# A change to a kernel

A Trainium2 kernel in Tile. Each change is traced through the code before it is run; then its result is given, and at the end why.

## The inputs

From the reference program:

~~~python
D_MODEL = 2048
BATCH = 1
SEQ = 256
DEPTH = 2
D_ATTN = D_MODEL
D_SSM = D_MODEL
D_MIX = D_ATTN + D_SSM
HEAD_DIM = 128
N_HEADS_ATTN = D_ATTN // HEAD_DIM
N_KV_GROUPS = 2
HEADS_PER_GROUP = N_HEADS_ATTN // N_KV_GROUPS
KV_WIDTH = N_KV_GROUPS * HEAD_DIM
CMP_BLOCK = 32
CMP_STRIDE = 16
CMP_RATIO = CMP_BLOCK // CMP_STRIDE
CMP_HIDDEN = 256
SLC_BLOCK = 64
N_SELECT = 16
WINDOW = 512
Q_BLOCK = 128
ROPE_THETA = 10000.0
NEG_INF = -1e30
SEL_FORCED = 1e4
SSM_HEAD_DIM = 64
N_HEADS_SSM = D_SSM // SSM_HEAD_DIM
N_SSM_GROUPS = 8
SSM_HEADS_PER_GROUP = N_HEADS_SSM // N_SSM_GROUPS
D_STATE = 128
CONV_WIDTH = 4
CONV_DIM = D_SSM + 2 * N_SSM_GROUPS * D_STATE
SSD_CHUNK = 256
PROJ_WIDTHS = (D_ATTN, KV_WIDTH, KV_WIDTH, KV_WIDTH, KV_WIDTH, KV_WIDTH, KV_WIDTH,
               3 * N_HEADS_ATTN, D_ATTN, CONV_DIM, N_HEADS_SSM, D_SSM)
D_PROJ = sum(PROJ_WIDTHS)
POS_OFFSET_MAX = 4096
kernel_name = "hymba_nsa_mamba2_hybrid"
_first_inputs = setup_inputs
~~~

The reference program's inputs, by name, type and shape:

~~~text
x: float32 [1, 256, 2048]
positions: int32 [1, 256]
norm_w: float32 [2, 2048]
w_in: float32 [2, 2048, 11856]
cmp_pe_k: float32 [2, 32, 128]
cmp_w1_k: float32 [2, 32, 128, 256]
cmp_w2_k: float32 [2, 256, 128]
cmp_pe_v: float32 [2, 32, 128]
cmp_w1_v: float32 [2, 32, 128, 256]
cmp_w2_v: float32 [2, 256, 128]
conv_w: float32 [2, 4, 4096]
conv_b: float32 [2, 4096]
dt_bias: float32 [2, 32]
a_log: float32 [2, 32]
d_skip: float32 [2, 32]
norm_attn_w: float32 [2, 2048]
norm_ssm_w: float32 [2, 2048]
w_out: float32 [2, 4096, 2048]
final_norm_w: float32 [2048]
~~~

## The kernel

This version passes the check below. Lines that stand in the diff are not repeated here, as marked.

~~~python
from contextlib import ExitStack
import numpy as np
import concourse.bacc as bacc
import concourse.bass as bass
import concourse.tile as tile
from concourse import mybir
from concourse._compat import with_exitstack
from concourse.bass_utils import run_bass_kernel_spmd
F32 = mybir.dt.float32
F32R = mybir.dt.float32r
I32 = mybir.dt.int32
AF = mybir.ActivationFunctionType
OP = mybir.AluOpType
SEQ, DM, DEPTH = 256, 2048, 2
NK = DM // 128
EPS = 1e-6
# ... lines 17 to 35 stand in the diff
def items():
    out = []
    n = 0
    for kind, i in coltiles():
        for hf in range(2):
            out.append(("p", kind, i, hf))
# ... lines 42 to 61 stand in the diff
    cnt = [0]
    def sb(shape, tag, dt=F32, bufs=1):
        cnt[0] += 1
        return pp.tile(shape, dt, tag=tag, name=f"{tag}_{cnt[0]}", bufs=bufs)
    def pst(tag, shape=(128, 512), bufs=1):
        cnt[0] += 1
        return qq.tile(list(shape), F32, tag=tag, name=f"p{tag}_{cnt[0]}", bufs=bufs)
    def act(out, in_, f=AF.Copy, **kw):
        ACT.activation(out, in_, f, **kw)
    def tt(out, a, b, op):
        DVE.tensor_tensor(out, a, b, op=op)
    def stt(out, a, s, b, op0, op1):
        DVE.scalar_tensor_tensor(out, a, s, b, op0=op0, op1=op1)
    def f(ap):
        return ap.bitcast(F32)
    def lo(out, full, hi):
        tt(out, full, f(hi), OP.subtract)
    def mm(out, lhsT, rhs, start, stop):
        PE.matmul(out, lhsT, rhs, start=start, stop=stop, skip_group_check=True)
    def mm3(out, ah, al, bh, bl, start, stop):
        mm(out, ah, bh, start, False)
        mm(out, ah, bl, False, False)
# ... lines 84 to 90 stand in the diff
            d = state["dma"]
            if d >= NR and (d - NR) not in consumed:
                return
# ... lines 94 to 111 stand in the diff
    nc.gpsimd.dma_start(cst, con)
    prm = sb([128, NP_], "par")
    nc.gpsimd.dma_start(prm, par[0])
    for c in range(1, 4):
        nc.gpsimd.dma_start(xT[:, 4 * c:4 * c + 4], xin[:, 4 * c:4 * c + 4])
    attn = sb([128, NK, SEQ], "att")
    reg = attn.rearrange("p a b -> p (a b)")
    posi = reg[:, 0:256].bitcast(I32)
    nc.gpsimd.dma_start(posi, bass.AP(tensor=pos.tensor, offset=pos.offset, ap=[[0, 128], [1, SEQ]]))
    pump_dma()
    ident = cst[:, C_ID:C_ID + 128]
    mk3 = cst[:, C_MK:C_MK + 384]
    ones = cst[:, C_MK + 128:C_MK + 256]
    tri = cst[:, C_MK:C_MK + 128]
    m2 = cst[:, C_M2:C_M2 + 256].rearrange("p (a b) -> p a b", a=2)
    cm = cst[:, C_CM:C_CM + 32].rearrange("p (a b) -> p a b", a=2)
    rv = cst[:, C_RV:C_RV + 1]
    i4 = cst[:, C_I4:C_I4 + 32]
    eps = sb([128, 1], "eps")
    DVE.memset(eps, EPS)
    sq = [None]
    cosT = sb([128, SEQ], "cos")
    sinT = sb([128, SEQ], "sin")
    def rope_tables():
        ang, n, r = (reg[:, 256 * j:256 * j + 256] for j in (1, 2, 3))
        DVE.tensor_copy(ang, posi)
        DVE.tensor_scalar(ang, ang, cst[:, C_IF:C_IF + 1], None, op0=OP.mult)
        MG = 12582912.0
        DVE.tensor_scalar(n, ang, float(np.float32(1 / (2 * np.pi))), MG, op0=OP.mult, op1=OP.add)
        DVE.tensor_scalar(n, n, -MG, None, op0=OP.add)
        rest = 2 * np.pi
        parts = []
        for bits in (7, 12, 12, 24):
            e = np.floor(np.log2(abs(rest)))
            q = 2.0 ** (e - bits + 1)
            c = np.round(rest / q) * q if bits < 24 else float(np.float32(rest))
            parts.append(float(c))
            rest -= c
        src = ang
        for c in parts:
            stt(r, n, -c, src, OP.mult, OP.add)
            src = r
        PI = float(np.nextafter(np.float32(np.pi), np.float32(0)))
        DVE.tensor_scalar(r, r, PI, -PI, op0=OP.min, op1=OP.max)
        act(sinT, r, AF.Sin)
        act(ang, r, AF.Sin, scale=0.5)
        tt(ang, ang, ang, OP.mult)
        DVE.tensor_scalar(cosT, ang, -2.0, 1.0, op0=OP.mult, op1=OP.add)
        DVE.tensor_scalar(sinT, sinT, cst[:, C_SG:C_SG + 1], None, op0=OP.mult)
    eR = sb([64, 32], "eR", F32R)
    act(eR, cst[0:64, C_E:C_E + 32])
# ... lines 163 to 176 stand in the diff
        mm(ps[:, :256], ones, sq_ap, True, True)
        yield
        v = sb([128, 256], "nv")
        y0 = sb([128, 256], "ny")
        act(v, ps[:, :256], AF.Identity, scale=1.0 / n, bias=eps)
# ... lines 182 to 191 stand in the diff
        if first:
# ... lines 193 to 206 stand in the diff
        for s in list(sides):
            try:
                next(s)
            except StopIteration:
                sides.remove(s)
    def after(fn):
        pending.append(fn)
    def evac(ps, dst):
# ... lines 215 to 228 stand in the diff
            for k in range(NK):
                sumsq(xT[:, k], k == 0)
# ... lines 231 to 244 stand in the diff
            ps = pst("t", bufs=2).rearrange("p (a b) -> p a b", a=4)
            for b in range(2):
                PE.transpose(ps[:, b, :], G[:, b * 128:b * 128 + 128], ident)
            yield
            W = [sb([128, 2, 32], f"gw{i}") for i in range(4)]
            x, e, z, q = W
            ea = sb([128, 32], "gea")
            tt(x, ps[:, 0:2, 64:96], prm[:, None, P_DTB:P_DTB + 32].to_broadcast([128, 2, 32]), OP.add)
            act(gates, ps[:, 0:2, 0:48], AF.Exp, scale=-1.0)
            stt(e, x, -1.0, x, OP.mult, OP.max)
            act(e, e, AF.Exp, scale=-1.0)
            act(ea, prm[:, P_AL:P_AL + 32], AF.Exp)
            yield
            DVE.tensor_scalar(gates, gates, 1.0, None, op0=OP.add)
            DVE.reciprocal(gates, gates)
            gv = gates.rearrange("p a (h b) -> p a h b", b=3)
            DVE.tensor_scalar(gv[:, 0, :, 0], gv[:, 0, :, 0], rv, None, op0=OP.mult)
            yield
            DVE.tensor_scalar(z, e, 2.0, None, op0=OP.add)
            DVE.reciprocal(z, z)
            tt(z, z, e, OP.mult)
            tt(e, z, z, OP.mult)
            DVE.tensor_scalar(q, e, 1.0 / 15, None, op0=OP.mult)
            for k in (13, 11, 9, 7, 5, 3):
                stt(q, q, 1.0 / k, e, OP.add, OP.mult)
            stt(q, q, 1.0, z, OP.add, OP.mult)
            DVE.tensor_scalar(q, q, 2.0, None, op0=OP.mult)
            stt(dts, x, 0.0, q, OP.max, OP.add)
            stt(z, dts, -1.0, ea[:, None, :].to_broadcast([128, 2, 32]), OP.mult, OP.mult)
            yield
            ps = pst("t", bufs=2)
            mm(ps[0:32, 0:256], z[:, 0, :], mk3[:, 0:256], True, False)
# ... lines 277 to 282 stand in the diff
            yield
            ps = pst("t", bufs=2)
            for b in range(2):
                PE.transpose(ps[:, b * 32:b * 32 + 32], cT[:, b * 128:b * 128 + 128], ident[0:32, 0:32])
            yield
# ... lines 288 to 299 stand in the diff
            mm(cb[:, 0:256], Bm[:, 0:128], Cm, True, True)
            mm(cb[:, 256:384], Bm[:, 128:256], Cm[:, 128:256], True, True)
            px = pst("t", bufs=2).rearrange("p (b c) -> p b c", b=2)
            for b in range(2):
                for c in range(2):
                    PE.transpose(px[:, b, c * 128:c * 128 + 128], CV[:, 2 + c, b * 128:b * 128 + 128], ident)
            yield
            cbm = reg[:, 1536:1920]
            tt(cbm, cb[:, :384], mk3, OP.mult)
            xdt = reg[:, 2048:2560].rearrange("p (b h c) -> p b h c", b=2, h=4)
            tt(xdt, px.rearrange("p b (h c) -> p b h c", h=4),
               dts[:, :, 4 * g:4 * g + 4, None].to_broadcast([128, 2, 4, 64]), OP.mult)
# ... lines 312 to 328 stand in the diff
                for j in range(2):
                    mm(py[64 * j:64 * j + 64, c], xdt[:, 0, 2 * c + j], E[:, 2 * c + j, 0:256], True, False)
                for j in range(2):
                    mm(py[64 * j:64 * j + 64, c, 128:256], xdt[:, 1, 2 * c + j], E[:, 2 * c + j, 256:384],
                       False, True)
            yield
            a = reg[:, 2560:3072].rearrange("p (c l) -> p c l", c=2)
            for c in range(2):
# ... lines 337 to 353 stand in the diff
                for r in range(2):
                    n = 16 - r
                    tt(U[:, r * 16:r * 16 + 16, g, 0:n], v[:, :, r:16],
                       pe[:, r * 16:r * 16 + 16, None].to_broadcast([128, 16, n]), OP.add)
        def cmp_side(kv, acc):
            s = sb([128, 256], "hv", bufs=2)
            act(s, acc[:, :256])
            yield
            ps = pst("t", bufs=2)
            for b in range(2):
                mm(ps[:, b * 32:b * 32 + 32], s[:, b * 128:b * 128 + 128], i4, True, True)
            yield
# ... lines 366 to 419 stand in the diff
            nm = sb([128, 2, 2, 3], "nm", bufs=2)
            sm = sb([128, 2, 2, 3], "sm", bufs=2)
# ... lines 422 to 432 stand in the diff
                return [s[:, 0:128], s[:, 128:256], s[:, 256:272],
                        s[:, 272:528].rearrange("p (a b) -> p a b", a=2),
                        s[:, 528:784].rearrange("p (a b) -> p a b", a=2), s[:, 784:800]]
            def ttr(o, i, m, acc):
                DVE.tensor_tensor_reduce(out=o, in0=i, in1=m, op0=OP.add, op1=OP.min, scale=SC,
                                         scalar=3e38, accum_out=acc)
            def masked(hh, s0, s1):
                v = views(hh)
                ins = [(s0[:, 0:128], m2[:, 1]), (s0[:, 128:256], m2[:, 1]), (s0[:, 256:272], cm[:, 0]),
                       (s1[:, :, 0:128], m2), (s1[:, :, 128:256], m2), (s1[:, 0, 256:272], cm[:, 1])]
                for j, (i, m) in enumerate(ins):
                    ttr(v[j], i, m, nm[:, hh, j // 3, j % 3:j % 3 + 1])
            def expo(hh):
                v = views(hh)
# ... lines 447 to 452 stand in the diff
            yield
            s = scores(1)
            expo(0)
            yield
            masked(1, *s)
            yield
            expo(1)
            yield
            DVE.reciprocal(sm, sm)
            gp = gates.rearrange("p a (h b) -> p h a b", b=3)[:, 2 * p:2 * p + 2]
            perm = (1, 2, 0)
            for j in range(3):
                tt(sm[:, :, :, j], sm[:, :, :, j], gp[:, :, :, perm[j]], OP.mult)
            w = S[:, :, 0:256].rearrange("p h (k c) -> p h k c", k=2)
            tt(w, w, sm[:, :, 0, 0:2, None].to_broadcast([128, 2, 2, 128]), OP.mult)
            w = S[:, :, 272:784].rearrange("p h (k c) -> p h k c", k=2)
            tt(w, w, sm[:, :, 1, 0:2, None].to_broadcast([128, 2, 2, 256]), OP.mult)
            for t, o in ((0, 256), (1, 784)):
                w = S[:, :, o:o + 16]
                tt(w, w, sm[:, :, t, 2:3].to_broadcast([128, 2, 16]), OP.mult)
            yield
            PH = sb([128, 1536], "B", F32R, bufs=2)
            PL = sb([128, 1536], "B", F32R, bufs=2)
            pts = []
            for k in range(2):
                pt = pst("t", bufs=2)
                for hh in range(2):
                    PE.transpose(pt[:, hh * 256:hh * 256 + 128], S[:, hh, 128 * k:128 * k + 128], ident)
                    PE.transpose(pt[:, hh * 256 + 128:hh * 256 + 256],
                                 S[:, hh, 272 + 256 * k:272 + 256 * k + 128], ident)
# ... lines 483 to 492 stand in the diff
                    PE.transpose(pt[:, k * 256 + hh * 128:k * 256 + hh * 128 + 128],
                                 S[:, hh, 400 + 256 * k:528 + 256 * k], ident)
            pk = pst("t", bufs=2)
            for hh in range(2):
                for t, o in ((0, 256), (1, 784)):
                    PE.transpose(pk[0:16, hh * 256 + 128 * t:hh * 256 + 128 * t + 128],
                                 S[:, hh, o:o + 16], ident)
# ... lines 500 to 509 stand in the diff
                vv = V[g][k]
# ... lines 511 to 516 stand in the diff
                vv = V[g][k]
                c = slice(1024 + 256 * k, 1280 + 256 * k)
                hv = PH[:, c].rearrange("p (h q) -> p h q", h=2)
                lv = PL[:, c].rearrange("p (h q) -> p h q", h=2)
# ... lines 521 to 527 stand in the diff
                POOL.tensor_tensor(sq[0], za[:, 0:256], za[:, 256:512], op=OP.add)
            else:
                for j in range(2):
                    POOL.tensor_tensor(sq[0], sq[0], za[:, 256 * j:256 * j + 256], op=OP.add)
            if p == 7:
# ... lines 533 to 546 stand in the diff
                evac(ps, G)
                sides.append(gd_side(G))
            elif kind in ("C", "B", "x"):
                g = i // 2 if kind == "x" else i
                if kind == "C":
                    if g % 2:
                        t = reg[:, 0:1536]
                    else:
                        t = sb([128, 1600], "A")[:, 0:1536]
                    C["CV"] = t.rearrange("p (a b) -> p a b", a=6)
                U = sb([128, 256], "hv", bufs=2)
                evac(ps, U)
                ct = {"C": 24 + i, "B": 16 + i, "x": i}[kind]
                s = {"C": 0, "B": 1, "x": 2 + i % 2}[kind]
                conv(U, C["CV"][:, s], ct)
            elif kind == "z":
                evac(ps, C["CV"][:, 4 + i % 2])
                if i % 2:
# ... lines 565 to 596 stand in the diff
            done = None
            if it[0] == "w":
                kv, j = it[1], it[2]
                if j == 0:
                    C["acc"] = pst("b2", (128, 1024)) if kv == 0 else pst("b1")
                acc = C["acc"]
                U = C["U", kv].rearrange("p r g n -> p r (g n)")
                rw = raw[i].rearrange("p (r c) -> p r c", r=4)
                for m in range(4):
                    mm(acc[32 * m:32 * m + 32, 0:256], U[:, 4 * j + m], rw[:, m], j == 0, j == 7)
                consumed.add(i)
# ... lines 608 to 622 stand in the diff
            wh = hi_t[i].rearrange("p (k c) -> p k c", k=8)
            wl = lo_t[i].rearrange("p (k c) -> p k c", k=8)
# ... lines 625 to 637 stand in the diff
                else:
                    def fin(d=it[1], mode=it[3], ps=ps):
                        tt(xT[:, d], xT[:, d], ps[:, 0:256], OP.add)
                        tt(xT[:, d], xT[:, d], ps[:, 256:512], OP.add)
                        if mode:
                            sumsq(xT[:, d], d == 0)
                    after(fin)
        for fn in pending:
            fn()
        pending[:] = []
        while sides:
            tick()
        if L + 1 < DEPTH:
            prm_old = prm
            prm = sb([128, NP_], "par")
            nc.gpsimd.dma_start(prm, par[L + 1])
    res = []
    for _ in rms(sq[0], DM, res):
        pass
    out = attn
    for k in range(NK):
        stt(out[:, k], xT[:, k], prm[:, P_FN + k:P_FN + k + 1], res[0], OP.mult, OP.mult)
        if k % 4 == 3:
            nc.sync.dma_start(y[:, k - 3:k + 1], out[:, k - 3:k + 1])
def constants():
    c = np.zeros((128, NC_), np.float32)
    i = np.arange(128)
    tri = (i[:, None] <= i[None, :]).astype(np.float32)
    c[:, C_ID:C_ID + 128] = np.eye(128)
    c[:, C_MK:C_MK + 128] = tri
    c[:, C_MK + 128:C_MK + 256] = 1.0
    c[:, C_MK + 256:C_MK + 384] = tri
    c[:, C_M2 + 128:C_M2 + 256] = np.where(i[None, :] <= i[:, None], 0.0, NEG)
    for b in range(2):
        t = i + 128 * b
        n = np.arange(16)
        ok = (16 * n[None, :] + 31 <= t[:, None]) & (n[None, :] < 15)
        c[:, C_CM + 16 * b:C_CM + 16 * b + 16] = np.where(ok, 0.0, NEG)
    c[:, C_RV] = i >= 31
    for r in range(64):
        c[r, C_E + r % 32] = 1.0
    for r in range(128):
        c[r, C_I4 + r % 32] = 1.0
    c[:, C_IF] = np.tile((10000.0 ** (-np.arange(64, dtype=np.float64) / 64)).astype(np.float32), 2)
    c[:, C_SG] = np.where(i < 64, 1.0, -1.0)
    return c
def pack_weights(w_in, w1k, w1v, w_out):
    out = np.empty((DEPTH * NI, 128, 1024), np.float32)
    for l in range(DEPTH):
        wi = w_in[l].reshape(2, 8, 128, -1)
        wo = w_out[l].reshape(4, 8, 128, -1)
        for n, it in enumerate(ITEMS):
            dst = out[l * NI + n]
            if it[0] == "p":
                kind, i, hf = it[1:]
                d3 = dst.reshape(128, 8, 128)
                if kind == "gd":
                    d3[:] = 0.0
                    d3[:, :, 0:48] = wi[hf][:, :, O_GATE:O_GATE + 48].transpose(1, 0, 2)
                    d3[:, :, 64:96] = wi[hf][:, :, O_DT:O_DT + 32].transpose(1, 0, 2)
                else:
                    c = COL0[kind] + 128 * i
                    d3[:] = wi[hf][:, :, c:c + 128].transpose(1, 0, 2)
            elif it[0] == "w":
                w = (w1k, w1v)[it[1]][l]
                dst.reshape(128, 4, 256)[:] = w[4 * it[2]:4 * it[2] + 4].transpose(1, 0, 2)
            else:
                d, kq = it[1], it[2]
                dst.reshape(128, 8, 128)[:] = wo[kq][:, :, 128 * d:128 * d + 128].transpose(1, 0, 2)
# ... lines 707 to 713 stand in the diff
        q = p[l]
        q[:, P_NW:P_NW + 16] = cols(norm_w[l])
        q[:, P_CW:P_CW + 128] = conv_w[l].reshape(4, 32, 128).transpose(2, 1, 0).reshape(128, 128)
        q[:, P_CB:P_CB + 32] = cols(conv_b[l])
        q[:, P_DS:P_DS + 16] = cols(np.repeat(d_skip[l], 64))
        q[:, P_NA:P_NA + 16] = cols(norm_attn_w[l])
# ... lines 720 to 727 stand in the diff
    return p
def layout(x, positions, norm_w, w_in, cmp_pe_k, cmp_w1_k, cmp_w2_k, cmp_pe_v, cmp_w1_v, cmp_w2_v,
           conv_w, conv_b, dt_bias, a_log, d_skip, norm_attn_w, norm_ssm_w, w_out, final_norm_w):
    A = lambda v: np.asarray(v)
    return [
# ... lines 733 to 743 stand in the diff
    aps = [nc.dram_tensor(n, a.shape, mybir.dt.from_np(a.dtype), kind="ExternalInput").ap()
           for n, a in zip(_NAMES, arrays)]
    y = nc.dram_tensor("y", (128, NK, SEQ), F32, kind="ExternalOutput").ap()
    with tile.TileContext(nc) as tc:
        body(tc, *aps, y)
    if not nc.is_finalized():
        nc.finalize()
    r = run_bass_kernel_spmd(nc, [dict(zip(_NAMES, arrays))], core_ids=[0])
    out = np.asarray(r.results[0]["y"])
    return np.ascontiguousarray(out.transpose(2, 1, 0).reshape(1, SEQ, DM))
~~~

## The check

Each version is built for the chip and then run in the instruction-level simulator with its race detector on. The run must end, and the outputs must be finite and agree with the reference within bounds. A version can fail by a data race, a semaphore race, a deadlock, NaN or inf, wrong values, a read of memory that it has not written, or a refusal by the build. The simulator fills memory that was never written with NaN and refuses most reads of bytes that still belong to an earlier tile. Tile gives a tile its slot at its first write; tiles of one tag take their slots in the order in which the code first writes them, while other ready work may be reordered; a deadlock over slots is found when the kernel is built.

## Change 1, to the kernel above

~~~diff
--- before.py
+++ after.py
@@ -17,19 +17,20 @@
 NEG = -1e30
 O_Q, O_KC, O_VC, O_KS, O_VS, O_KW, O_VW = 0, 2048, 2304, 2560, 2816, 3072, 3328
 O_GATE, O_ZA, O_X, O_B, O_C, O_DT, O_ZS = 3584, 3632, 5680, 7728, 8752, 9776, 9808
-NX = 8
 P_NW, P_CW, P_CB, P_DS, P_NA, P_NS = 0, 16, 144, 176, 192, 208
-P_PE, P_W2, P_DTB, P_AL, P_FN, NP_ = 224, 288, 800, 832, 864, 880
+P_PE, P_DTB, P_AL, P_FN, NP_ = 224, 288, 320, 352, 368
 C_ID, C_MK, C_M2, C_CM, C_RV, C_E, C_I4, C_IF, C_SG, NC_ = 0, 128, 512, 768, 800, 801, 833, 865, 866, 867
 def coltiles():
     t = [("gd", 0)]
     for g in range(8):
         t += [("C", g), ("B", g), ("x", 2 * g), ("x", 2 * g + 1), ("z", 2 * g), ("z", 2 * g + 1)]
     t += [("kc", 0), ("kc", 1), ("vc", 0), ("vc", 1)]
-    for g in range(2):
-        t += [("ks", g), ("kw", g), ("vs", g), ("vw", g)]
+    t += [("ks", 0), ("kw", 0), ("ks", 1), ("kw", 1), ("q", 0), ("q", 1)]
+    t += [("vs", 0), ("vw", 0), ("vs", 1), ("vw", 1)]
     for p in range(8):
-        t += [("q", 2 * p), ("q", 2 * p + 1), ("za", 2 * p), ("za", 2 * p + 1)]
+        if p < 7:
+            t += [("q", 2 * p + 2), ("q", 2 * p + 3)]
+        t += [("za", 2 * p), ("za", 2 * p + 1)]
     return t
 COL0 = {"C": O_C, "B": O_B, "x": O_X, "z": O_ZS, "kc": O_KC, "vc": O_VC, "ks": O_KS,
         "kw": O_KW, "vs": O_VS, "vw": O_VW, "q": O_Q, "za": O_ZA}
@@ -42,20 +43,17 @@
             if kind in ("ks", "kw", "vs", "vw"):
                 out.append(("w", n // 8, n % 8, 0))
                 n += 1
-    for d in range(NX):
-        out += [("o", d, 2, 0), ("o", d, 3, 0)]
-    for d in range(NX):
-        out += [("o", d, 0, 1), ("o", d, 1, 1)]
-    for d in range(NX, NK):
-        out += [("o", d, kq, 2) for kq in (2, 3, 0, 1)]
+    for half in range(2):
+        for d in range(NK):
+            out += [("o", d, 2 - 2 * half, half), ("o", d, 3 - 2 * half, half)]
     return out
 ITEMS = items()
 NI = len(ITEMS)
 @with_exitstack
-def body(ctx: ExitStack, tc: tile.TileContext, wst, xin, pos, par, con, y, dbg=None):
+def body(ctx: ExitStack, tc: tile.TileContext, wst, xin, pos, w2, par, con, y):
     nc = tc.nc
     ACT, DVE, PE, POOL = nc.scalar, nc.vector, nc.tensor, nc.gpsimd
-    NR, LA, NH = 4, 2, 3
+    NR, NH, NL, LH, LL = 4, 4, 4, 2, 2
     pp = ctx.enter_context(tc.tile_pool(name="pp", bufs=1))
     qq = ctx.enter_context(tc.tile_pool(name="qq", bufs=1, space=bass.MemoryType.PSUM))
     ctx.enter_context(tc.manual_schedule())
@@ -84,7 +82,7 @@
         mm(out, al, bh, False, stop)
     wtot = DEPTH * NI
     raw, hi_t, lo_t = {}, {}, {}
-    state = {"dma": 0, "split": 0}
+    state = {"dma": 0, "hi": 0, "lo": 0}
     consumed = set()
     def pump_dma():
         while state["dma"] < wtot:
@@ -94,18 +92,21 @@
             raw[d] = sb([128, 1024], "wr", bufs=NR)
             nc.sync.dma_start(raw[d], wst[d])
             state["dma"] += 1
-    def split_to(j):
-        while state["split"] <= min(j, wtot - 1):
-            i = state["split"]
-            state["split"] += 1
-            if ITEMS[i % NI][0] == "w":
-                continue
-            hi_t[i] = sb([128, 1024], "wh", F32R, bufs=NH)
-            lo_t[i] = sb([128, 1024], "wl", F32R, bufs=NH)
-            act(hi_t[i], raw[i])
-            lo(lo_t[i], raw[i], hi_t[i])
-            consumed.add(i)
-            pump_dma()
+    def split(i):
+        while state["hi"] <= min(i + LH, wtot - 1):
+            j = state["hi"]
+            state["hi"] += 1
+            if ITEMS[j % NI][0] != "w":
+                hi_t[j] = sb([128, 1024], "wh", F32R, bufs=NH)
+                act(hi_t[j], raw[j])
+        while state["lo"] <= min(i + LL, wtot - 1):
+            j = state["lo"]
+            state["lo"] += 1
+            if ITEMS[j % NI][0] != "w":
+                lo_t[j] = sb([128, 1024], "wl", F32R, bufs=NL)
+                lo(lo_t[j], raw[j], hi_t[j])
+                consumed.add(j)
+                pump_dma()
     xT = sb([128, NK, SEQ], "xT")
     nc.gpsimd.dma_start(xT[:, 0:4], xin[:, 0:4])
     cst = sb([128, NC_], "con")
@@ -163,14 +164,13 @@
     KT = [sb([128, 2, 2, 272], f"KT{g}", F32R) for g in range(2)]
     V = [[sb([128, 2, 2, 128], f"V{g}{k}", F32R) for k in range(2)] for g in range(2)]
     VC = [sb([96, 128], f"VC{g}", F32R) for g in range(2)]
-    PC = [sb([96, 512], "PC", F32R)]
+    PC = [None]
     for t in KT:
         POOL.memset(f(t[:, :, 0, 256:272]), 0.0)
-    for t in VC + PC:
+    for t in VC:
         POOL.memset(f(t), 0.0)
     cs = sb([128, 2, 32], "cs")
     dts = sb([128, 2, 32], "dts")
-    cum2 = sb([64, SEQ], "cum2", F32R)
     gates = sb([128, 2, 48], "gates")
     def rms(sq_ap, n, res):
         ps = pst("t", bufs=2)
@@ -182,10 +182,9 @@
         act(y0, v, AF.Ln)
         act(y0, y0, AF.Exp, scale=-0.5)
         yield
-        t = sb([128, 256], "nt")
-        stt(t, v, -0.5, y0, OP.mult, OP.mult)
-        tt(t, t, y0, OP.mult)
-        stt(v, t, 1.5, y0, OP.add, OP.mult)
+        stt(v, v, -0.5, y0, OP.mult, OP.mult)
+        tt(v, v, y0, OP.mult)
+        stt(v, v, 1.5, y0, OP.add, OP.mult)
         res.append(v)
         yield
     def sumsq(x_ap, first):
@@ -193,14 +192,9 @@
             sq[0] = sb([128, 256], "SQ")
             act(sq[0], x_ap, AF.Square)
         else:
-            t = sb([128, 256], "sqt")
+            t = sb([128, 256], "ev")
             act(t, x_ap, AF.Square)
             POOL.tensor_tensor(sq[0], sq[0], t, op=OP.add)
-    def scaled(src, wcol, r, dst):
-        t = sb([128, 256], "hv", bufs=2)
-        stt(t, src, wcol, r, OP.mult, OP.mult)
-        act(dst[:, :256], t)
-        lo(dst[:, 256:], t, dst[:, :256])
     sides = []
     pending = []
     def tick():
@@ -215,14 +209,15 @@
         t = sb([128, 256], "ev")
         act(t, ps[:, 256:512])
         tt(dst, ps[:, :256], t, OP.add)
-    def rope(u, r, c, s):
+    def rope(u, c, s):
         n = u.shape[-1]
         t = sb([128, 256], "rt")
         t = t[:, :n] if len(u.shape) == 2 else t[:, :u.shape[1] * n].rearrange("p (a b) -> p a b", b=n)
         tt(t[0:64], u[64:128], s[64:128], OP.mult)
         tt(t[64:128], u[0:64], s[0:64], OP.mult)
-        tt(r, u, c, OP.mult)
-        tt(r, r, t, OP.add)
+        tt(u, u, c, OP.mult)
+        tt(u, u, t, OP.add)
+    rope_tables()
     for L in range(DEPTH):
         base = L * NI
         if L == 0:
@@ -231,14 +226,18 @@
         res = []
         for _ in rms(sq[0], DM, res):
             pass
-        split_to(base + LA - 1)
+        split(base - 1)
         h = []
         for k in range(NK):
             t = sb([128, 512], f"h{k}", F32R)
-            scaled(xT[:, k], prm[:, P_NW + k:P_NW + k + 1], res[0], t)
             h.append(t)
-        if L == 0:
-            rope_tables()
+            v = sb([128, 256], "hv", bufs=2)
+            stt(v, xT[:, k], prm[:, P_NW + k:P_NW + k + 1], res[0], OP.mult, OP.mult)
+            act(t[:, :256], v)
+            if k:
+                lo(h[k - 1][:, 256:], prev, h[k - 1][:, :256])
+            prev = v
+        lo(h[-1][:, 256:], prev, h[-1][:, :256])
         ms = [None] * NK
         C = {}
         def gd_side(G):
@@ -277,6 +276,7 @@
             mm(ps[0:32, 128:256], z[:, 1, :], tri, False, True)
             yield
             cT = sb([128, 256], "rt")[0:32]
+            cum2 = C["cum2"] = sb([96, 512], "PC", F32R)[0:64, 0:256]
             act(cum2[0:32], ps[0:32, :256])
             act(cT, ps[0:32, :256])
             lo(cum2[32:64], cT, cum2[0:32])
@@ -288,12 +288,13 @@
             DVE.tensor_copy(cs, ps[:, 0:64].rearrange("p (a b) -> p a b", a=2))
         def conv(U, dst, ct):
             w = prm[:, P_CW + 4 * ct:P_CW + 4 * ct + 4]
-            act(dst, U, AF.Identity, scale=w[:, 3:4], bias=prm[:, P_CB + ct:P_CB + ct + 1])
+            DVE.tensor_scalar(dst, U, w[:, 3:4], prm[:, P_CB + ct:P_CB + ct + 1], op0=OP.mult, op1=OP.add)
             for tap in (2, 1, 0):
                 s = 3 - tap
                 stt(dst[:, s:], U[:, :256 - s], w[:, tap:tap + 1], dst[:, s:], OP.mult, OP.add)
         def ssm_side(g, CV):
             act(CV, CV, AF.Silu)
+            yield
             yield
             cb = pst("b1")
             Bm, Cm = CV[:, 1], CV[:, 0]
@@ -312,17 +313,21 @@
             yield
             pc = pst("b2", (128, 1024)).rearrange("p (h l) -> p h l", h=4)
             for hh in range(4):
-                mm(pc[:, hh], eR[:, 4 * g + hh:4 * g + hh + 1].to_broadcast([64, 128]), cum2, True, True)
+                mm(pc[:, hh], eR[:, 4 * g + hh:4 * g + hh + 1].to_broadcast([64, 128]), C["cum2"], True, True)
             E = sb([128, 1536], "B", bufs=2).rearrange("p (h l) -> p h l", h=4)
             yield
             for hh in range(4):
                 c = 4 * g + hh
                 act(E[:, hh, 0:256], pc[:, hh], AF.Relu, scale=-1.0, bias=cs[:, 0, c:c + 1])
                 act(E[:, hh, 256:384], pc[:, hh, 128:256], AF.Relu, scale=-1.0, bias=cs[:, 1, c:c + 1])
+                if hh == 1:
+                    yield
             yield
             act(E, E, AF.Exp, scale=-1.0)
             yield
+            yield
             tt(E, E, cbm[:, None, :].to_broadcast([128, 4, 384]), OP.mult)
+            yield
             yield
             py = pst("o").rearrange("p (c l) -> p c l", c=2)
             for c in range(2):
@@ -337,17 +342,28 @@
                 stt(a[:, c], CV[:, 2 + c], prm[:, P_DS + 2 * g + c:P_DS + 2 * g + c + 1], py[:, c],
                     OP.mult, OP.add)
             tt(a, a, CV[:, 4:6], OP.mult)
+            yield
             s = reg[:, 3072:3584].rearrange("p (c l) -> p c l", c=2)
             act(s, a, AF.Square)
-            POOL.tensor_tensor(s[:, 0], s[:, 0], s[:, 1], op=OP.add)
+            yield
+            tt(s[:, 0], s[:, 0], s[:, 1], OP.add)
+            yield
             yield
             res = []
             yield from rms(s[:, 0], 256, res)
+            m = reg[:, 3584:4096].rearrange("p (c l) -> p c l", c=2)
+            for c in range(2):
+                k = 2 * g + c
+                stt(m[:, c], a[:, c], prm[:, P_NS + k:P_NS + k + 1], res[0], OP.mult, OP.mult)
+            yield
             for c in range(2):
                 k = 2 * g + c
                 ms[k] = sb([128, 512], f"s{k}", F32R)
-                scaled(a[:, c], prm[:, P_NS + k:P_NS + k + 1], res[0], ms[k])
-                yield
+                act(ms[k][:, :256], m[:, c])
+            yield
+            for c in range(2):
+                k = 2 * g + c
+                lo(ms[k][:, 256:], m[:, c], ms[k][:, :256])
         def build_U(kc, U, pe):
             for g in range(2):
                 v = kc[:, g].rearrange("p (c i) -> p i c", i=16)
@@ -366,54 +382,62 @@
             hd = sb([128, 2, 32], "hd")
             act(hd, ps[:, 0:64].rearrange("p (a b) -> p a b", a=2), AF.Silu)
             yield
-            w2 = prm[:, P_W2 + 256 * kv:P_W2 + 256 * kv + 256].rearrange("p (a b) -> p a b", a=2)
+            wc = C["w2"][:, 2 * kv:2 * kv + 2]
             ps = pst("t", bufs=2)
             if kv == 0:
                 for b in range(2):
-                    mm(ps[:, 0:32], w2[:, b], hd[:, b], b == 0, b == 1)
+                    mm(ps[:, 0:32], wc[:, b], hd[:, b], b == 0, b == 1)
                 yield
                 u = sb([128, 2, 16], "cu")
-                r = sb([128, 2, 16], "cr")
                 act(u, ps[:, 0:32].rearrange("p (a b) -> p a b", a=2))
                 bc = [t[:, None, 31::16].to_broadcast([128, 2, 15]) for t in (cosT, sinT)]
-                rope(u[:, :, 0:15], r[:, :, 0:15], bc[0], bc[1])
+                rope(u[:, :, 0:15], bc[0], bc[1])
+                yield
                 for g in range(2):
-                    act(KT[g][:, 0, 0, 256:271], r[:, g, 0:15])
-                    lo(KT[g][:, 1, 0, 256:271], r[:, g, 0:15], KT[g][:, 0, 0, 256:271])
+                    act(KT[g][:, 0, 0, 256:271], u[:, g, 0:15])
+                    lo(KT[g][:, 1, 0, 256:271], u[:, g, 0:15], KT[g][:, 0, 0, 256:271])
+                C["kcmp"] = 1
             else:
                 for g in range(2):
                     for b in range(2):
-                        mm(ps[0:16, g * 128:g * 128 + 128], hd[:, b, g * 16:g * 16 + 16], w2[:, b],
+                        mm(ps[0:16, g * 128:g * 128 + 128], hd[:, b, g * 16:g * 16 + 16], wc[:, b],
                            b == 0, b == 1)
                 yield
                 for g in range(2):
                     act(VC[g][0:16], ps[0:16, g * 128:g * 128 + 128])
                     act(VC[g][32:48], ps[0:16, g * 128:g * 128 + 128])
                     lo(VC[g][64:80], ps[0:16, g * 128:g * 128 + 128], VC[g][0:16])
+                C["vcmp"] = 1
         def k_side(u, g, b):
-            r = sb([128, 256], "hv", bufs=2)
-            rope(u, r, cosT, sinT)
-            yield
-            r = r.rearrange("p (a b) -> p a b", a=2)
+            yield
+            rope(u, cosT, sinT)
+            yield
+            u = u.rearrange("p (a b) -> p a b", a=2)
             c = slice(128 * b, 128 * b + 128)
-            act(KT[g][:, 0, :, c], r)
-            lo(KT[g][:, 1, :, c], r, KT[g][:, 0, :, c])
+            act(KT[g][:, 0, :, c], u)
+            yield
+            lo(KT[g][:, 1, :, c], u, KT[g][:, 0, :, c])
         def v_side(u, g, b):
+            yield
             ps = pst("t", bufs=2)
             for t in range(2):
                 PE.transpose(ps[:, t * 128:t * 128 + 128], u[:, t * 128:t * 128 + 128], ident)
             yield
             p3 = ps[:, 0:256].rearrange("p (a b) -> p a b", a=2)
             act(V[g][b][:, :, 0], p3)
+            yield
             lo(V[g][b][:, :, 1], p3, V[g][b][:, :, 0])
-        def q_side(u, Q):
-            r = sb([128, 256], "hv", bufs=2)
-            rope(u, r, cosT, sinT)
-            yield
-            act(Q[:, 0], r)
-            lo(Q[:, 1], r, Q[:, 0])
+        def q_side(u, Q, p):
+            yield
+            rope(u, cosT, sinT)
+            yield
+            act(Q[:, 0], u)
+            yield
+            lo(Q[:, 1], u, Q[:, 0])
+            if p is not None:
+                sides.append(att_side(p, (C["Q", 2 * p], C["Q", 2 * p + 1])))
         SC = -float(128 ** -0.5)
-        def att_side(p, Q, za):
+        def att_side(p, Q):
             g = p // 4
             kt = KT[g]
             S = sb([128, 2, 800], "A")
@@ -422,11 +446,11 @@
             def scores(hh):
                 s0 = pst("b1")
                 for i, (a, b) in enumerate(((0, 0), (0, 1), (1, 0))):
-                    mm(s0[:, :272], Q[:, hh, a, 0:128], kt[:, b, 0, :], i == 0, i == 2)
+                    mm(s0[:, :272], Q[hh][:, a, 0:128], kt[:, b, 0, :], i == 0, i == 2)
                 s1 = pst("b2", (128, 1024))
                 for i, (a, b) in enumerate(((0, 0), (0, 1), (1, 0))):
-                    mm(s1[:, 0:272], Q[:, hh, a, 128:256], kt[:, b, 0, :], i == 0, i == 2)
-                    mm(s1[:, 512:768], Q[:, hh, a, 128:256], kt[:, b, 1, 0:256], i == 0, i == 2)
+                    mm(s1[:, 0:272], Q[hh][:, a, 128:256], kt[:, b, 0, :], i == 0, i == 2)
+                    mm(s1[:, 512:768], Q[hh][:, a, 128:256], kt[:, b, 1, 0:256], i == 0, i == 2)
                 return s0, s1.rearrange("p (a b) -> p a b", a=2)
             def views(hh):
                 s = S[:, hh]
@@ -447,6 +471,8 @@
                 for j in range(6):
                     act(v[j], v[j], AF.Exp, scale=-1.0, bias=nm[:, hh, j // 3, j % 3:j % 3 + 1],
                         accum_out=sm[:, hh, j // 3, j % 3:j % 3 + 1])
+            while "kcmp" not in C:
+                yield
             s = scores(0)
             yield
             masked(0, *s)
@@ -483,10 +509,11 @@
                 pts.append(pt)
             yield
             for k in range(2):
+                act(PH[:, 512 * k:512 * k + 512], pts[k])
+            yield
+            for k in range(2):
                 c = slice(512 * k, 512 * k + 512)
-                act(PH[:, c], pts[k])
                 lo(PL[:, c], pts[k], PH[:, c])
-            yield
             pt = pst("t", bufs=2)
             for k in range(2):
                 for hh in range(2):
@@ -500,10 +527,11 @@
             yield
             c = slice(1024, 1536)
             act(PH[:, c], pt)
-            lo(PL[:, c], pt, PH[:, c])
             pcc = PC[0]
             act(pcc[0:16], pk[0:16])
             act(pcc[64:80], pk[0:16])
+            yield
+            lo(PL[:, c], pt, PH[:, c])
             lo(pcc[32:48], pk[0:16], pcc[0:16])
             o = pst("o")
             for k in range(2):
@@ -511,6 +539,8 @@
                 c = slice(512 * k, 512 * k + 512)
                 mm3(o, vv[:, 0, 0], vv[:, 0, 1], PH[:, c], PL[:, c], k == 0, False)
             yield
+            while "vcmp" not in C:
+                yield
             mm(o, VC[g], pcc, False, False)
             o2 = o.rearrange("p (h q) -> p h q", h=2)[:, :, 128:256]
             for k in range(2):
@@ -521,7 +551,11 @@
                 mm3(o2, vv[:, 1, 0], vv[:, 1, 1], hv, lv, False, k == 1)
             yield
             a = reg[:, 512 * p:512 * p + 512]
+            while ("zs", p) not in C:
+                yield
+            za = C["za"]
             tt(a, o, za, OP.mult)
+            yield
             act(za, a, AF.Square)
             if p == 0:
                 sq[0] = sb([128, 256], "SQ")
@@ -533,14 +567,16 @@
                 yield
                 res = []
                 yield from rms(sq[0], DM, res)
-                for k in range(NK):
-                    ma[k] = sb([128, 512], f"h{k}", F32R)
-                    scaled(attn[:, k], prm[:, P_NA + k:P_NA + k + 1], res[0], ma[k])
-                    if k % 2 and k > 2:
-                        yield
+                for k in range(NK + 2):
+                    if k < NK:
+                        stt(attn[:, k], attn[:, k], prm[:, P_NA + k:P_NA + k + 1], res[0], OP.mult, OP.mult)
+                    if 0 < k <= NK:
+                        ma[k - 1] = sb([128, 512], f"h{k - 1}", F32R)
+                        act(ma[k - 1][:, :256], attn[:, k - 1])
+                    if k > 1:
+                        lo(ma[k - 2][:, 256:], attn[:, k - 2], ma[k - 2][:, :256])
+                    yield
         ma = [None] * NK
-        def start_att(p):
-            sides.append(att_side(p, C["Q"], C["za"]))
         def on_coltile(kind, i, ps):
             if kind == "gd":
                 G = sb([128, 256], "hv", bufs=2)
@@ -565,32 +601,42 @@
                     sides.append(ssm_side(i // 2, C["CV"]))
             elif kind in ("kc", "vc"):
                 if i == 0:
-                    C["kc"] = sb([128, 2, 256], "za", bufs=2)
+                    C["kc"] = sb([128, 2, 256], "za")
+                    if kind == "kc":
+                        PC[0] = sb([96, 512], "PC", F32R)
+                        POOL.memset(f(PC[0]), 0.0)
+                        X = sb([128, 1600], "A")
+                        C["U", 1] = X[:, 0:1024].rearrange("p (r g n) -> p r g n", r=32, g=2)
+                        C["w2"] = X[:, 1024:1536].rearrange("p (a b) -> p a b", a=4)
+                        nc.gpsimd.dma_start(C["w2"], w2[L])
+                        C["U", 0] = sb([128, 1536], "B", bufs=2)[:, 0:1024].rearrange(
+                            "p (r g n) -> p r g n", r=32, g=2)
                 evac(ps, C["kc"][:, i])
                 if i == 1:
                     kv = int(kind == "vc")
-                    U = sb([128, 32, 2, 16], "AQ"[1 - kv])
-                    C["U", kv] = U
+                    U = C["U", kv]
                     POOL.memset(U[:, 16:32, :, 15:16], 0.0)
                     build_U(C["kc"], U, prm[:, P_PE + 32 * kv:P_PE + 32 * kv + 32])
             elif kind in ("ks", "kw", "vs", "vw"):
-                u = sb([128, 256], "uu", bufs=2)
+                u = sb([128, 256], "uu", bufs=3)
                 evac(ps, u)
                 sides.append((k_side if kind[0] == "k" else v_side)(u, i, int(kind[1] == "w")))
             elif kind == "q":
-                u = sb([128, 256], "uu", bufs=2)
+                u = sb([128, 256], "uu", bufs=3)
                 evac(ps, u)
-                if i % 2 == 0:
-                    C["Q"] = sb([128, 2, 2, 256], "Q", F32R)
-                sides.append(q_side(u, C["Q"][:, i % 2]))
+                C["Q", i] = sb([128, 2, 256], "Q", F32R, bufs=2)
+                sides.append(q_side(u, C["Q", i], i // 2 if i % 2 else None))
             elif kind == "za":
                 if i % 2 == 0:
-                    C["za"] = sb([128, 512], "za", bufs=2)
-                    start_att(i // 2)
+                    C["za"] = sb([128, 512], "za")
                 z = C["za"]
                 evac(ps, z[:, 256 * (i % 2):256 * (i % 2) + 256])
                 if i % 2:
-                    act(z, z, AF.Silu)
+                    def zs(z=z, p=i // 2):
+                        yield
+                        act(z, z, AF.Silu)
+                        C["zs", p] = 1
+                    sides.append(zs())
         ps = None
         for n, it in enumerate(ITEMS):
             i = base + n
@@ -608,15 +654,14 @@
                 pump_dma()
                 if j == 7:
                     sides.append(cmp_side(kv, acc))
-                split_to(i + LA)
+                split(i)
                 continue
             if it[0] == "p":
                 first, last = it[3] == 0, it[3] == 1
                 src = h[8 * it[3]:8 * it[3] + 8]
             else:
-                d, kq, mode = it[1:]
-                first = kq == (0 if mode == 1 else 2)
-                last = kq == (3 if mode == 0 else 1)
+                d, kq = it[1:3]
+                first, last = kq % 2 == 0, kq % 2 == 1
                 src = ms[8 * kq - 16:8 * kq - 8] if kq >= 2 else ma[8 * kq:8 * kq + 8]
             if first:
                 ps = pst("pj", bufs=2)
@@ -625,13 +670,11 @@
             for k in range(8):
                 mm(ps, wh[:, k], src[k], first and k == 0, False)
                 mm(ps[:, 0:256], wl[:, k], src[k][:, 0:256], False, last and k == 7)
-            split_to(i + LA)
+            split(i)
             todo, pending[:] = list(pending), []
             for fn in todo:
                 fn()
             tick()
-            if it[0] == "o":
-                tick()
             if last:
                 if it[0] == "p":
                     after(lambda kind=it[1], j=it[2], ps=ps: on_coltile(kind, j, ps))
@@ -707,7 +750,7 @@
     return out
 def cols(v):
     return v.reshape(-1, 128).T
-def pack_params(norm_w, pe_k, w2_k, pe_v, w2_v, conv_w, conv_b, dt_bias, a_log, d_skip,
+def pack_params(norm_w, pe_k, pe_v, conv_w, conv_b, dt_bias, a_log, d_skip,
                 norm_attn_w, norm_ssm_w, final_norm_w):
     p = np.zeros((DEPTH, 128, NP_), np.float32)
     for l in range(DEPTH):
@@ -720,8 +763,6 @@
         q[:, P_NS:P_NS + 16] = cols(norm_ssm_w[l])
         q[:, P_PE:P_PE + 32] = pe_k[l].T
         q[:, P_PE + 32:P_PE + 64] = pe_v[l].T
-        for j, w in enumerate((w2_k, w2_v)):
-            q[:, P_W2 + 256 * j:P_W2 + 256 * j + 256] = w[l].reshape(2, 128, 128).transpose(1, 0, 2).reshape(128, 256)
         q[:, P_DTB:P_DTB + 32] = dt_bias[l][None, :]
         q[:, P_AL:P_AL + 32] = a_log[l][None, :]
         q[:, P_FN:P_FN + 16] = cols(final_norm_w)
@@ -733,11 +774,12 @@
         pack_weights(A(w_in), A(cmp_w1_k), A(cmp_w1_v), A(w_out)),
         np.ascontiguousarray(A(x)[0].T.reshape(NK, 128, SEQ).transpose(1, 0, 2)),
         np.ascontiguousarray(A(positions)[0]),
-        pack_params(A(norm_w), A(cmp_pe_k), A(cmp_w2_k), A(cmp_pe_v), A(cmp_w2_v), A(conv_w), A(conv_b),
+        np.ascontiguousarray(np.stack([A(cmp_w2_k), A(cmp_w2_v)], 1).reshape(DEPTH, 4, 128, 128).transpose(0, 2, 1, 3)),
+        pack_params(A(norm_w), A(cmp_pe_k), A(cmp_pe_v), A(conv_w), A(conv_b),
                     A(dt_bias), A(a_log), A(d_skip), A(norm_attn_w), A(norm_ssm_w), A(final_norm_w)),
         constants(),
     ]
-_NAMES = ("wst", "xin", "pos", "par", "con")
+_NAMES = ("wst", "xin", "pos", "w2", "par", "con")
 def kernel(**inputs):
     arrays = layout(**inputs)
     nc = bacc.Bacc("TRN2", target_bir_lowering=False, num_devices=1)
~~~

### Trace

1. Diff, in order.
 - Params: `P_W2` leaves `prm`; `w2` becomes a DRAM input. `coltiles` moves `q` 0 and 1 ahead of `vs`/`vw`, and each later `q` pair ahead of the preceding `za` pair.
 - `items`: output tiles go in two halves over kq.
 - `split`: tags `wh` and `wl` (four slots each), with separate cursors.
 - `PC` becomes a per-layer tile, shared by tag with `cum2`; `rms` works in place; `sumsq` uses `ev`; `rope` works in place; `rope_tables` moves ahead of the layers.
 - `h` is built in a staggered loop on `hv`. `conv` moves to DVE. `ssm_side` gains yields and scratch at `reg[:, 3584:4096]`.
 - `cmp_side` reads `C["w2"]` and sets `kcmp`/`vcmp`. `k_side`, `v_side` and `q_side` gain yields; `q_side` appends `att_side`.
 - `att_side` takes two `Q` tiles, waits on `kcmp`, `vcmp` and `("zs", p)`, and reads `C["za"]` late.
 - `on_coltile`: `za` falls to one slot; U1 and `w2` live in an `A` tile, U0 in a `B` tile; `uu` has three slots.
 - Output loop: one tick per item. Host packing follows.

2. Host and split. `P_DTB` 288+32=320, `P_AL` 320+32=352, `P_FN` 352+16=368=`NP_`: consistent. w2 becomes (DEPTH,128,4,128), matching the `[128,4,128]` view; index 2*kv+b is right. `split(base - 1)` advances both cursors to base+1; `split(i)` reaches i+2, so item i+1 is split before its matmuls. `hi` of j is written before `lo` of j reads it. Closed.

3. Output order. `2 - 2 * half` gives kq 2,3 (first, last), then 0,1. `kq % 2` sets start and stop; mode is `half`, so `sumsq` runs only in the second half. Each d is added twice into xT. Closed.

4. SSM neighbours. `m` at columns 3584:4096 is disjoint from `s` at 3072:3584 and `a` at 2560:3072. The third operand of `conv`'s DVE `tensor_scalar` is a [128,1] fp32 column, which the Trainium skill's VectorE page allows as a per-partition scalar. Closed.

5. Tick clock for the middle of a layer. A `p` item issues its matmuls, runs the pending functions, then ticks; a `w` item ends in `continue` without a tick. Each coltile has two ticks. With ks0 at ticks 0,1: kw0 2,3; ks1 4,5; kw1 6,7; q0 8,9; q1 10,11; vs0 12,13; vw0 14,15; vs1 16,17; vw1 18,19; q2 20,21; q3 22,23. A coltile's `on_coltile` runs just before the tick of the next coltile's first item. The `w` items sit after ticks 0..7 (kv=0) and 12..19 (kv=1).

6. When does pair 0's attention start? q1's `on_coltile` is at tick 12, so `q_side` gives: 12 bare yield, 13 rope, 14 `act(Q[:, 0], u)`, 15 `lo`, then `sides.append(att_side(...))`. `tick` iterates `list(sides)`, so attention first runs at tick 16.
 `cmp_side(0)` is appended after tick 7: 8 copies acc, 9 the `i4` matmuls, 10 Silu, 11 the w2 matmuls, 12 rope, 13 the KT writes and `C["kcmp"] = 1`. The `while "kcmp" not in C` loop is therefore passed at once at tick 16.
 Attention then goes: 16 scores(0), 17 masked(0), 18 scores(1) and expo(0), 19 masked(1), 20 expo(1), 21 reciprocal and gating, 22 `pst("t", bufs=2)` twice with transposes of `S`.

7. When does `cmp_side(1)` run? Its j==7 item falls after tick 19: 20 copies acc, 21 `i4` into a `t` tile, 22 `hd`, 23 a new `t` tile written by `mm(ps[0:16, ...], hd[...], wc[:, b], ...)`.

8. Who holds tag `A` at tick 17? `X = sb([128, 1600], "A")` was made when kc's first column was evacuated, with U1 in 0:1024 and w2 in 1024:1536. Its last reader is the tick-23 matmul of `cmp_side(1)` through `wc`. `S = sb([128, 2, 800], "A")` is the next tile of that one-slot tag, and its first write is `masked(0)` at tick 17. That DVE write needs X released, hence needs the tick-23 matmul.
 In code order DVE stops at tick 17, while later `evac` calls on DVE must free the two `pj` slots before PE can reach tick 23. This is a circle.

9. Could reordering of ready work open it? The tick-23 `ps` is a `t` tile. In code order the two `pts` tiles of tick 22 come earlier under tag `t`, and tiles of a tag are first written in code order. `pts` is written by transposes of `S`. So: `S` first write → X released → tick-23 matmul into `t` → after `pts` first writes → reads of `S`, which follow its first write. The cycle holds in the dependencies themselves, not only in queue order. No printed line breaks it; `vcmp` gates only a later point of attention.

10. A second collision, on PSUM tag `b1` (one slot). `pst("b1")` for kv=1 is first written after tick 12 and gets its remaining matmuls up to after tick 19; its reader is at tick 20. `scores(0)` at tick 16 does `s0 = pst("b1")`, and its PE matmuls precede those of j=4..7. They wait for a release that later PE matmuls must feed. In program order this alone deadlocks; the cycle of step 9 does not depend on it.

11. Remaining places. `za` has one slot: za0's tile for p=0 is followed by za2 eight ticks later. With attention starting ahead of its `za`, the intended reads would fall between; this comes later than step 9. `Q` has two slots: q2's first Q write, at tick 24, follows scores(1) at 18, so it is harmless. `uu` with three slots covers the overlapping sides. `PC` after `cum2`: kc0's memset waits for the last `cum2` read in `ssm_side(7)`, which on the printed yields is about ten ticks in. z15's side starts at kc0's first item, one coltile before PC is made, and its `cum2` matmuls run at about its fourth tick, so this is tight; it is a slot matter of the same kind.

12. Forecast. Values, shapes and packing look consistent, so wrong numbers are not what would come first. The `A`/`t` cycle of steps 8 and 9 is met in layer 0 on every schedule, and the `b1` collision agrees with it. A slot cycle of this kind would be found at build time, as a deadlock.

Verdict before the run: it deadlocks (chance of passing: 5 in 100).

### Result

The version deadlocked.

~~~text
DeadlockException: Deadlock detected!
Tile pb1_741_4060 (needed by I-4061, InstMatmult from kernel.py::78) is waiting for a slot of tag 'b1' of pool 'qq' (bufs=1); all of that tag's slots are held by pb1_713_3916.
Tile wr_748_4113 (needed by I-4114, InstDMACopy from kernel.py::93) is waiting for a slot of tag 'wr' of pool 'pp' (bufs=4); all of that tag's slots are held by wr_726_3995, wr_731_4027, wr_743_4075, wr_744_4077.
If the tiles on a line above must be live at the same time, raise bufs= for their tag or give some of them another tag.
  line 789, in kernel: with tile.TileContext(nc) as tc:
~~~

## Trying a fix

Step 10 found it: `pb1_713_3916` is the kv=1 accumulator, `pb1_741_4060` is `s0`, and I-4061 is its first score matmul; the `wr` queue is held up behind it. Repair: finish both compressions before tick 16. Step 11's `za` also slips: pair 6 reads pair 7's `C["za"]`.

~~~diff
--- before.py
+++ after.py
@@ -41,7 +41,7 @@
         for hf in range(2):
             out.append(("p", kind, i, hf))
-            if kind in ("ks", "kw", "vs", "vw"):
-                out.append(("w", n // 8, n % 8, 0))
-                n += 1
+            if kind in ("ks", "kw"):
+                out += [("w", n // 8, n % 8 + j, 0) for j in range(2)]
+                n += 2
     for half in range(2):
         for d in range(NK):
@@ -554,7 +554,7 @@
             while ("zs", p) not in C:
                 yield
-            za = C["za"]
-            tt(a, o, za, OP.mult)
-            yield
+            tt(a, o, a, OP.mult)
+            yield
+            za = sb([128, 512], "za")
             act(za, a, AF.Square)
             if p == 0:
@@ -628,7 +628,5 @@
                 sides.append(q_side(u, C["Q", i], i // 2 if i % 2 else None))
             elif kind == "za":
-                if i % 2 == 0:
-                    C["za"] = sb([128, 512], "za")
-                z = C["za"]
+                z = reg[:, 512 * (i // 2):512 * (i // 2) + 512]
                 evac(ps, z[:, 256 * (i % 2):256 * (i % 2) + 256])
                 if i % 2:
~~~

Sixteen `w` items still exist, two after each `ks`/`kw` half. `cmp_side(0)` runs at ticks 4 to 9 and `cmp_side(1)` at 8 to 12, so `b1` and `A` are free before attention at 16. Each gate pair now sits in its own `reg` columns, unused since tick 13, and `za` only holds squares; no space is added. Remaining risks are tag `t` around tick 22, where PE waits for `v_side`, and faults in layer 1 that the deadlock hid. Chance of passing: 77 in 100.

The patched version passed the check.

The run confirms the patched version in the check (not run on a chip); no run parted the `w` move from the two `za` hunks, so the pair 6 slip rests on the count. It cures the slot deadlock and gives up running the kv=1 `w` matmuls beside `vs`/`vw`. "`za` only holds squares" is false: `C["kc"]` still uses that tag, for kc and vc.

## Why change 1 failed

A new tile of a one-slot tag may not be needed by a matmul issued ahead of PE work that the slot's release waits for; `bufs=1` and the issue order decide it. Before the change every `w` item preceded any `q`, and attention began at `za`.

Second rule, by count: a side must bind its tile before the dictionary entry is replaced. The earlier `start_att` passed `C["za"]` as an argument, with two slots.

On a chip. The build stops while the instructions are being ordered, so no program exists and nothing reaches a chip.

The trace in hindsight. Step 10 decided it. Step 12 ranked the `A`/`t` cycle first, yet the message names no `A` tile. That cycle recounts as sound (`masked(0)` at 17, the `wc` matmul at 23) but was not run alone; the patched version lacks it, since the last `wc` matmul moves to tick 11.

Step 11 is false in "about ten ticks in": the last `cum2` matmuls come at the side's fifth tick, two ticks after the PC memset is issued. The patched version leaves that memset in place and passes, so the PC doubt is not borne out. Step 11 also lets the `za` reads fall between, and step 12 finds the values consistent; for pair 6 the count is against both: za14 replaces `C["za"]` just before tick 78, and the read comes at 80.

To carry over. When a change starts a consumer earlier, list for each one-slot tag, in SBUF as in PSUM, the tile still in use at that tick, and check that nothing its release waits for is issued, on the same engine, behind an instruction that needs the new tile. Where a side looks a tile up late, count to the last pair as well as the first.
